# A change to a kernel

A Trainium2 kernel in raw Bass. Each change is traced through the code before it is run; then its result is given, and at the end why.

## The inputs

From the reference program:

~~~python
D_MODEL = 1024
BATCH = 1
SEQ = 256
DEPTH = 2
N_ATTN_HEADS = 8
HEAD_DIM = 64
ATTN_WIDTH = N_ATTN_HEADS * HEAD_DIM
CONV_WIDTH = D_MODEL - ATTN_WIDTH
CONV_GROUPS = 8
MIX_WIDTH = ATTN_WIDTH + CONV_WIDTH
CONV_KERNEL = 31
IDX_HEADS = 8
IDX_DIM = 64
TOPK_KEYS = 256
ROPE_THETA = 500000.0
ROPE_DIM = HEAD_DIM // 4
Q_BLOCK = 128
PEER_HEADS = 8
PEER_KEYS = 128
PEER_EXPERTS = PEER_KEYS * PEER_KEYS
PEER_QDIM = 256
PEER_TOPK = 16
PEER_BLOCK = 128
NORM_EPS = 1e-6
IN_SIZES = (ATTN_WIDTH, ATTN_WIDTH, ATTN_WIDTH, IDX_HEADS * IDX_DIM, IDX_DIM, IDX_HEADS, 2 * CONV_WIDTH)
IN_COLS = 3 * ATTN_WIDTH + IDX_HEADS * IDX_DIM + IDX_DIM + IDX_HEADS + 2 * CONV_WIDTH
kernel_name = "hymba_dsa_conformer_peer_trunk"
F32 = jnp.float32
_drawn_inputs = setup_inputs
def setup_inputs(seed: int = 0) -> dict:
    key = jax.random.key(seed)
    ks = jax.random.split(key, 24)
    n = jax.random.normal
    L, D = DEPTH, D_MODEL
    x = n(ks[0], (BATCH, SEQ, D), F32)
    c = n(ks[1], (BATCH, D), F32)
    positions = jnp.broadcast_to(jnp.arange(SEQ, dtype=jnp.int32)[None, :], (BATCH, SEQ))
    w_ada = n(ks[2], (L, D, 6 * D), F32) * (0.5 * D ** -0.5)
    b_ada = n(ks[3], (L, 6 * D), F32) * 0.02
    w_in = n(ks[4], (L, D, IN_COLS), F32) * D ** -0.5
    q_norm_g = 1.0 + 0.02 * n(ks[5], (L, HEAD_DIM), F32)
    k_norm_g = 1.0 + 0.02 * n(ks[6], (L, HEAD_DIM), F32)
    idx_k_ln_g = 1.0 + 0.02 * n(ks[7], (L, IDX_DIM), F32)
    idx_k_ln_b = 0.02 * n(ks[8], (L, IDX_DIM), F32)
    conv_dw = n(ks[9], (L, CONV_KERNEL, CONV_WIDTH), F32) * CONV_KERNEL ** -0.5
    conv_b = 0.02 * n(ks[10], (L, CONV_WIDTH), F32)
    conv_ln_g = 1.0 + 0.02 * n(ks[11], (L, CONV_WIDTH), F32)
    conv_ln_b = 0.02 * n(ks[12], (L, CONV_WIDTH), F32)
    out_g_attn = 1.0 + 0.02 * n(ks[13], (L, ATTN_WIDTH), F32)
    out_g_conv = 1.0 + 0.02 * n(ks[14], (L, CONV_WIDTH), F32)
    w_out = n(ks[15], (L, MIX_WIDTH, D), F32) * MIX_WIDTH ** -0.5
    peer_wq = n(ks[16], (L, D, PEER_HEADS * PEER_QDIM), F32) * D ** -0.5
    peer_sub_keys = n(ks[17], (L, PEER_HEADS, 2, PEER_KEYS, PEER_QDIM // 2), F32) * (PEER_QDIM // 2) ** -0.5
    peer_u = n(ks[18], (L, PEER_EXPERTS, D), F32) * D ** -0.5
    peer_v = n(ks[19], (L, PEER_EXPERTS, D), F32) * PEER_HEADS ** -0.5
    return {"x": x, "c": c, "positions": positions, "w_ada": w_ada, "b_ada": b_ada,
            "w_in": w_in, "q_norm_g": q_norm_g, "k_norm_g": k_norm_g,
            "idx_k_ln_g": idx_k_ln_g, "idx_k_ln_b": idx_k_ln_b, "conv_dw": conv_dw,
            "conv_b": conv_b, "conv_ln_g": conv_ln_g, "conv_ln_b": conv_ln_b,
            "out_g_attn": out_g_attn, "out_g_conv": out_g_conv, "w_out": w_out,
            "peer_wq": peer_wq, "peer_sub_keys": peer_sub_keys, "peer_u": peer_u,
            "peer_v": peer_v}
def setup_inputs(seed=0):
    import zlib
    import numpy as np
    out = dict(_drawn_inputs(seed))
    spreads = {}
    factors = {'q_norm_g': 6.37,
     'k_norm_g': 6.756,
     'idx_k_ln_g': 2.854,
     'idx_k_ln_b': 3.391,
     'conv_b': 3.435,
     'conv_ln_g': 4.477,
     'conv_ln_b': 4.922,
     'out_g_attn': 5.047,
     'out_g_conv': 4.95}
    for name, (base, spread) in spreads.items():
        noise = np.random.default_rng([zlib.crc32(name.encode()), seed]).standard_normal(out[name].shape)
        drawn = base * np.exp(spread * noise) if base else spread * noise
        out[name] = __import__('jax').numpy.asarray(drawn.astype(out[name].dtype))
    for name, factor in factors.items():
        out[name] = (out[name] * factor).astype(out[name].dtype)
    return out
~~~

## The kernel

This version passes the check below. Parts that the changes do not touch are left out, as marked.

~~~python
from contextlib import ExitStack
import numpy as np
import concourse.bass as bass
from concourse import mybir
F32 = mybir.dt.float32
I32 = mybir.dt.int32
U32 = mybir.dt.uint32
ALU = mybir.AluOpType
ACT = mybir.ActivationFunctionType
AX = mybir.AxisListType
P = 128
NORM_EPS = 1e-6
# ... lines 13 to 16 left out
RING = 4
WSLOTS = 4
SLOTS = 13
HB, YB = 4, 6
CONV_BANK, PV_BANK = 6, 7
PARTS = 4
class Chain:
# ... lines 24 to 26 left out
        self(ins, wait=False)
# ... lines 28 to 31 left out
    def __call__(self, ins, sem=None, wait=True):
# ... lines 33 to 36 left out
        if wait:
            self.eng.wait_ge(s, n)
CAND_ROWS = [(0, 0, 1, 16), (16, 1, 3, 8), (40, 4, 4, 4), (56, 8, 8, 1)]
NCAND = 64
# ... lines 41 to 59 stand in the diff
    steps, turn = [], None
# ... lines 61 to 68 left out
def plan():
    seq = []
    def block(*name):
        seq.append(("block", name))
    def job(*name):
        seq.append(("job", name))
    def ada(p, where):
        for kind, l, b in ada_steps(p, where):
            if kind == "ada":
                block("ada", l, b)
# ... lines 79 to 105 stand in the diff
                job("skT", p, n)
# ... lines 107 to 113 left out
        for q in range(2):
            job("mT", p, q)
# ... lines 116 to 121 stand in the diff
            job("h2T", p, q)
# ... lines 123 to 132 stand in the diff
    return seq
def trunk(nc, x, c, positions, w_ada, b_ada, w_in, q_norm_g, k_norm_g, idx_k_ln_g, idx_k_ln_b,
          conv_dw, conv_b, conv_ln_g, conv_ln_b, out_g_attn, out_g_conv, w_out, peer_wq,
          peer_sub_keys, peer_u, peer_v, out):
    _, T, D = x.shape
    L = w_ada.shape[0]
    DH = q_norm_g.shape[1]
    TAPS, CW = conv_dw.shape[1:]
    AW = out_g_attn.shape[1]
    NH = AW // DH
    NI = NH
    ROT = DH // 4
    HALF = ROT // 2
    KT = D // P
    CT = CW // P
# ... lines 148 to 163 left out
    use_at = {u: i for i, u in enumerate(uses)}
    first_halves = [u for u in uses if (u[0], 1) in use_at and u[1] == 0]
    half_count = {u: i + 1 for i, u in enumerate(first_halves)}
    with ExitStack() as ctx:
        def sb(name, shape, dt=F32):
            return ctx.enter_context(nc.sbuf_tensor(name, shape, dt))
        def sem(name):
            return ctx.enter_context(nc.semaphore(name))
        xs = sb("xs", [P, 2, D])
        rows = sb("rows", [P, SLOTS, D])
        wring = sb("wring", [P, WSLOTS, 4 * 512])
        g1 = sb("g1", [P, D])
        g2 = sb("g2", [P, D])
        ln_gb = sb("ln_gb", [P, 2, CW])
        hT = sb("hT", [P, KT, P])
        hb = sb("hb", [P, D])
        pj = sb("pj", [P, 26 * DH])
        vals = sb("vals", [P, 2, AW])
        kT = sb("kT", [P, 4, T])
        kiT = sb("kiT", [P, T])
        hc = sb("hc", [P, CT, TAPS - 1 + T])
        diag_eq = sb("diag_eq", [P, 2, 8, P])
        mixed_use = sb("mixed_use", [P, 8 * 512])
        bias = sb("bias", [P, T])
# ... lines 188 to 196 left out
        ident = sb("ident", [P, P])
# ... lines 198 to 200 left out
        ones = sb("ones", [1, P])
        gain_small = sb("gain_small", [P, 4, DH])
        rope = sb("rope", [P, 2, 2, HALF])
# ... lines 204 to 209 left out
        wis = sb("wis", [P, NI])
        rs = sb("rs", [P, 16])
        halfv = sb("halfv", [P, 16])
        newt = sb("newt", [P, 16])
        bn6 = sb("bn6", [P, 6])
        mv = sb("mv", [P, 2])
        m8 = sb("m8", [P, 8])
        negm = sb("negm", [P, 2, 4])
# ... lines 218 to 238 left out
        lg = part(0, 1024).rearrange("p (b n) -> p b n", b=2)
        ex = part(1024, 1024).rearrange("p (b n) -> p b n", b=2)
        pt = part(2048, 1024).rearrange("p (b n) -> p b n", b=2)
        qT = part(3072, 512).rearrange("p (j t) -> p j t", j=4)
        qiT = part(3584, 512).rearrange("p (j t) -> p j t", j=4)
        sc = part(0, 2048).rearrange("p (g n) -> p g n", g=16)
        qpT = part(2048, 2048).rearrange("p (g t) -> p g t", g=16)
        relu = lg
        score, work = ex[:, 0, 0:T], ex[:, 1, 0:T]
        rt = pt[:, 0, :].rearrange("p (b n) -> p b n", b=2)
        sig = pt[:, 1, :]
        pjh = pj[:, :].rearrange("p (h d) -> p h d", d=DH)
        diags = diag_eq
        eq = diag_eq[:, 0, 0:4, :].rearrange("p b n -> p (b n)")
        ps = ctx.enter_context(nc.psum_tensor("ps", [P, 8, 512], F32))
        full = [sem(f"bank{b}_full") for b in range(RING)]
        free = [sem(f"bank{b}_free") for b in range(RING)]
        w_landed = [sem(f"weights_landed{s}") for s in range(WSLOTS)]
        half_used = sem("half_used")
        x_landed = [sem(f"x_landed{t}") for t in range(2)]
        c_landed = sem("c_landed")
# ... lines 260 to 265 stand in the diff
        act_step = sem("act_step")
# ... lines 267 to 270 left out
        rope_ready = sem("rope_ready")
        rope_args = sem("rope_args")
        h_ready = sem("h_ready")
        hT_ready = sem("hT_ready")
        sig_ready = sem("sig_ready")
        glu_done = sem("glu_done")
        diag_ready = sem("diag_ready")
        diag_used = sem("diag_used")
        conv_full = sem("conv_full")
        conv_taken = sem("conv_taken")
        proj_ready = sem("proj_ready")
        idx_ready = sem("idx_ready")
        idxT_ready = sem("idxT_ready")
        relu_ready = sem("relu_ready")
        relu_used = sem("relu_used")
        qk_ready = sem("qk_ready")
        qkT_ready = sem("qkT_ready")
# ... lines 288 to 294 left out
        silu_in = sem("silu_in")
        silu_done = sem("silu_done")
# ... lines 297 to 305 left out
        sel_ready = sem("sel_ready")
# ... lines 307 to 316 left out
        def bank(name):
            n = job_at[name]
            return n % RING, n // RING + 1
        def wait_full(eng, name):
            b, n = bank(name)
            eng.wait_ge(full[b], n)
            return ps[:, b, :]
# ... lines 324 to 330 left out
        def wait_row(eng, n):
            eng.wait_ge(row_landed[n % SLOTS], 16 * (n // SLOTS + 1))
        def wait_slot_free(eng, n):
            if n >= SLOTS:
                p, i = divmod(n - SLOTS, 2 * P)
                if i < P:
# ... lines 337 to 342 stand in the diff
            eng.dma_start(cw_raw[0:TAPS, :], conv_dw[l]).then_inc(small_landed[l], 16)
            eng.dma_start(cw_raw[TAPS:TAPS + 1, :], conv_b[l:l + 1, :]).then_inc(small_landed[l], 16)
            eng.dma_start(g_raw[0:4, :], out_g_attn[l, :].rearrange("(k n) -> k n", k=4)).then_inc(small_landed[l], 16)
            eng.dma_start(g_raw[4:8, :], out_g_conv[l, :].rearrange("(k n) -> k n", k=4)).then_inc(small_landed[l], 16)
            eng.dma_start(ln_gb[:, 0, :], conv_ln_g[l, :].partition_broadcast(P)).then_inc(small_landed[l], 16)
            eng.dma_start(ln_gb[:, 1, :], conv_ln_b[l, :].partition_broadcast(P)).then_inc(small_landed[l], 16)
# ... lines 349 to 351 left out
        def _(sp):
# ... lines 353 to 365 left out
            done_small = False
            for i, (name, h) in enumerate(uses):
# ... lines 368 to 374 stand in the diff
                    small_loads(sp, 1)
                    done_small = True
# ... lines 377 to 398 left out
        def _(pool):
            seq_ = Chain(pool, pool_step)
            pool.dma_start(brow[:, :], b_ada.rearrange("l (b n) -> (l b) n", n=512)).then_inc(brow_landed, 16)
# ... lines 402 to 408 stand in the diff
            seq_(pool.affine_select(out=tri[:, :], in_=tri[:, :], compare_op=ALU.is_ge, fill=NEG,
# ... lines 410 to 413 left out
            for i, first in enumerate(cand_start):
                seq_(pool.memset(row_start[:, i:i + 1], float(first)))
# ... lines 416 to 422 stand in the diff
            for p in range(PARTS):
                for k in range(P):
                    if k % 32 == 0:
                        pool.wait_ge(sel_ready, 4 * p + k // 32 + 1)
# ... lines 427 to 440 left out
        def _(pe):
# ... lines 442 to 445 left out
            def half(name, h, k=4):
                if h == 0:
                    next_is("block", name)
                i = use_at[(name, h)]
                pe.wait_ge(w_landed[i % WSLOTS], 16 * (i // WSLOTS + 1))
                return wring[:, i % WSLOTS, :].rearrange("p (k n) -> p k n", k=k)
            def open_job(*name):
                next_is("job", name)
                b, n = bank(name)
                if n > 1:
                    pe.wait_ge(free[b], n - 1)
                return b, ps[:, b, :]
            def turn4(name, srcs):
                b, o = open_job(*name)
                for i, s in enumerate(srcs):
                    n = s.shape[0]
                    ins = pe.transpose(o[:, i * n:(i + 1) * n], s, ident[0:n, 0:n])
                ins.then_inc(full[b], 1)
# ... lines 464 to 502 left out
            def proj(name, lhs):
                w = half(name, 0)
                b, o = open_job(*name)
                for h in range(2):
                    if h:
                        w = half(name, 1)
                    for j in range(4):
                        ins = pe.matmul(o, lhs[:, 4 * h + j, :], w[:, j, :], start=h + j == 0, stop=4 * h + j == 7)
                    if h == 0:
                        ins.then_inc(half_used, 1)
                ins.then_inc(full[b], 1)
            def proj_turned(block, name, rhs):
                w = [half(block, 0), half(block, 1)]
                b, o = open_job(*name)
                for i in range(4):
                    for k in range(KT):
                        ins = pe.matmul(o[:, i * P:(i + 1) * P], w[k // 4][:, k % 4, i * P:(i + 1) * P], rhs[:, k, :],
                                        start=k == 0, stop=k == KT - 1)
                        if (i, k) == (3, 3):
                            ins.then_inc(half_used, 1)
                ins.then_inc(full[b], 1)
            def conv(p, pair):
# ... lines 525 to 530 stand in the diff
                for n in (2 * pair, 2 * pair + 1):
                    ct, i0, i1 = CONV_BATCH[n]
                    cols = slice(ct * P, (ct + 1) * P)
                    if i0 == 0:
                        pe.matmul(o[:, cols], ident[0:TAPS + 1, TAPS:TAPS + 1].to_broadcast([TAPS + 1, P]),
# ... lines 536 to 542 stand in the diff
                    pe.wait_ge(diag_used, 16 * (p + 1))
                    pe.sem_inc(conv_full, 1)
            v_done = [0]
            def v_to(p, upto):
# ... lines 547 to 557 left out
                                ins.then_inc(v_used, 1)
# ... lines 559 to 601 stand in the diff
                    for i, h in enumerate(heads):
                        r = (h % 2) * DH
                        ins = pe.matmul(o[:, i * nk:(i + 1) * nk], qT[r:r + DH, h // 2, :], kT[r:r + DH, h // 2, 0:nk],
                                        start=True, stop=True)
                    ins.then_inc(full[b], 1)
                def values(n):
                    _, heads, nk = HEAD_SETS[n]
# ... lines 609 to 614 left out
                    ins.then_inc(pv_full, 1)
# ... lines 616 to 642 stand in the diff
                for q in range(2):
                    turn4(("mT", p, q), [hb[:, (4 * q + i) * P:(4 * q + i + 1) * P] for i in range(4)])
# ... lines 645 to 650 stand in the diff
                pe.wait_ge(spread_ready, p + 1)
                if p:
                    pe.wait_ge(y_taken, p)
                if p + 1 < PARTS:
                    pe.wait_ge(conv_taken, p + 2)
                    pe.wait_ge(pv_taken, p + 2)
                v_done[0] = 0
            def second(p):
# ... lines 659 to 671 left out
                def subkeys(b_):
                    pe.wait_ge(qpT_ready, 4 * p + b_ + 1)
                    b, o = open_job("s", p, b_)
                    for i in range(4):
                        g = 4 * b_ + i
                        ins = pe.matmul(o[:, i * NK:(i + 1) * NK], qpT[:, g, :], skT[:, g, :], start=True, stop=True)
                    ins.then_inc(full[b], 1)
# ... lines 679 to 688 stand in the diff
                turn4(("eT", p), [expert[:, :]])
                v_to(p - 1, 32)
            stage_at = {}
            for where in STAGE_PLACES:
# ... lines 693 to 699 stand in the diff
            for p in range(PARTS):
# ... lines 701 to 709 left out
        def _(act):
            seq_ = Chain(act, act_step)
            n_stage = [0]
            def evac(name, dst, sem_done, src=None):
                o = wait_full(act, name)
                b, n = bank(name)
                act.copy(dst, o if src is None else src(o)).then_inc(free[b], 1)
                if sem_done is not None:
                    act.wait_ge(free[b], n)
                    act.sem_inc(sem_done, 1)
            def evac_scaled(name, q, sem_done, scale, shift=None):
                o = wait_full(act, name)
                b, n = bank(name)
                for i in range(4):
                    k = 4 * q + i
                    ins = act.activation(hT[:, k, :], o[:, i * P:(i + 1) * P], ACT.Identity,
                                         bias=0.0 if shift is None else shift[:, k:k + 1], scale=scale[:, k:k + 1])
# ... lines 727 to 733 stand in the diff
                    b, n = bank(name)
                    if kind == "adaT" and b_ in ROW_BLOCKS:
                        g, ready = (g1, g1_ready) if b_ < 6 else (g2, g2_ready)
                        act.copy(g[:, 512 * (b_ % 2):512 * (b_ % 2) + 512], o).then_inc(free[b], 1)
                        act.wait_ge(free[b], n)
                        act.sem_inc(ready, 1)
                    elif kind == "adaT":
                        act.copy(modcol[:, l, b_ // 2, 4 * (b_ % 2):4 * (b_ % 2) + 4], o[:, 0:P:32]).then_inc(free[b], 1)
                        act.wait_ge(free[b], n)
                    else:
                        act.copy(stages[:, n_stage[0] % 2, :], o[:, 0:P]).then_inc(free[b], 1)
# ... lines 745 to 817 stand in the diff
                    if n == ns[-1]:
                        ada(p, "S")
# ... lines 820 to 832 stand in the diff
                    evac_scaled(("h2T", p, q), q, h2T_ready, modcol[:, l, 4, :], modcol[:, l, 3, :])
                def scores(b_):
# ... lines 835 to 854 stand in the diff
                if p + 1 < PARTS:
# ... lines 856 to 861 left out
        def _(dve):
            seq_ = Chain(dve, dve_step)
            tt, ts, stt = dve.tensor_tensor, dve.tensor_scalar, dve.scalar_tensor_tensor
            def rsqrt(last, width):
                seq_(last)
                v, y, s = halfv[:, 0:width], rs[:, 0:width], newt[:, 0:width]
                seq_(ts(y.bitcast(I32), v.bitcast(I32), -0.5, SEED, ALU.mult, ALU.add))
                for _ in range(3):
                    if width == 1:
                        seq_(stt(s, y, v, y, ALU.mult, ALU.mult))
                    else:
                        seq_(tt(s, y, y, ALU.mult))
                        seq_(tt(s, s, v, ALU.mult))
                    seq_(stt(y, s, 1.5, y, ALU.subtract, ALU.mult))
            def give(ins, name):
                b, n = bank(name)
                ins.then_inc(free[b], 1)
                dve.wait_ge(free[b], n)
# ... lines 880 to 959 left out
            def first(p):
                l, t = divmod(p, 2)
                def more_dots(n):
                    dots_to(p - 1, dotted[0] + n)
# ... lines 964 to 966 left out
                else:
# ... lines 968 to 974 stand in the diff
                ki = pjh[:, 24, :]
# ... lines 976 to 981 left out
                if p == 0:
# ... lines 983 to 989 stand in the diff
                seq_(tt(sq, qk, qk, ALU.mult))
                seq_(dve.tensor_reduce(halfv[:, 0:16], sq, AX.X, ALU.add))
                rsqrt(ts(halfv[:, 0:16], halfv[:, 0:16], 0.5 / DH, 0.5 * NORM_EPS, ALU.mult, ALU.add), 16)
                seq_(tt(qk, qk, rs[:, 0:16].unsqueeze(2).to_broadcast([P, 16, DH]), ALU.mult))
# ... lines 994 to 1004 stand in the diff
                    name = ("S", l, n)
# ... lines 1006 to 1011 left out
# ... lines 1012 to 1043 stand in the diff
                seq_(tt(ha.rearrange("p (h d) -> p h d", d=DH), ps[:, PV_BANK, :].rearrange("p (h d) -> p h d", d=DH),
# ... lines 1045 to 1153 left out
            for p in range(PARTS):
# ... lines 1155 to 1159 left out
                coefficients(p)
# ... lines 1161 to 1167 stand in the diff
def kernel(**inputs):
# ... lines 1169 to 1180 left out
~~~

## The check

Each version is built for the chip and then run in the instruction-level simulator with its race detector on. The run must end, and the outputs must be finite and agree with the reference within bounds. A version can fail by a data race, a semaphore race, a deadlock, NaN or inf, wrong values, a read of memory that it has not written, or a refusal by the build. The simulator fills memory that was never written with NaN and refuses most reads of bytes that still belong to an earlier tile.

## Change 1, to the kernel above

~~~diff
--- before.py
+++ after.py
@@ -41,19 +41,19 @@
 CONV_BATCH = [(ct, i, min(i + 8, 31)) for ct in range(4) for i in range(0, 31, 8)]
 HEAD_SETS = [(0, (0, 2, 4, 6), 128), (0, (1, 3, 5, 7), 128),
              (1, (0, 2), 256), (1, (4, 6), 256), (1, (1, 3), 256), (1, (5, 7), 256)]
-FIRST_DOTS = (0, 10, 22, 34)
 CHUNKS = [(0, 1), (2, 3, 4, 5)]
 ROW_BLOCKS = (4, 5, 10, 11)
-CONV_BETWEEN = [((1, 2, 3), (4, 5), (6,), (7,)),
-                ((1,), (2,), (3,), (4,), (5,), (6,), (7,), ())]
+CONV_BETWEEN = [(1, 2, 3), (4, 5), (6,), (7,)]
+FIRST_DOTS = (0, 10, 22, 34)
 ADA = {
     (0, "pre"): [(0, 0), (0, 1), (0, 2), (0, 3)],
     (0, "S"): [(0, 4), (0, 5)],
     (0, "mix"): [(0, 6), (0, 7), (0, 8), (0, 9)],
-    (0, "qp1"): [(1, 0), (1, 1)],
-    (0, "qp2"): [(1, 2), (1, 3)],
-    (0, "tail"): [(1, 6), (1, 7), (1, 8), (1, 9), (0, 10), (0, 11)],
+    (0, "out"): [(1, 0), (1, 1)],
+    (0, "tail"): [(1, 2), (1, 3)],
+    (1, "S"): [(0, 10), (0, 11)],
     (2, "S"): [(1, 4), (1, 5)],
+    (2, "mix"): [(1, 6), (1, 7), (1, 8), (1, 9)],
     (3, "S"): [(1, 10), (1, 11)],
 }
 def ada_steps(p, where):
@@ -79,27 +79,39 @@
             job(kind, l, b)
     for p in range(PARTS):
         l, t = divmod(p, 2)
-        ada(p, "pre")
         if t == 0:
             job("wT", l)
+        ada(p, "pre")
         for q in range(2):
             job("hT", p, q)
-        for name in ("qi", "ki", "q", "k"):
-            block(name, p)
-            job(name, p)
-        job("iT", p)
-        job("kiT", p)
-        for n in CHUNKS[t]:
-            job("dot", l, n)
-        for name in ("cg", "ca"):
-            block(name, p)
-            job(name, p)
-        job("qT", p)
-        job("kT", p)
+        if p == 0:
+            for name in ("qi", "ki", "q", "k"):
+                block(name, p)
+                job(name, p)
+            job("iT", p)
+            job("kiT", p)
+            for n in CHUNKS[t]:
+                job("dot", l, n)
+            for name in ("cg", "ca"):
+                block(name, p)
+                job(name, p)
+            job("qT", p)
+            job("kT", p)
+        else:
+            for name in ("cg", "ca", "qi", "ki", "q", "k", "v"):
+                block(name, p)
+                job(name, p)
+            job("iT", p)
+            job("kiT", p)
+            for n in CHUNKS[t]:
+                job("dot", l, n)
+            job("qT", p)
+            job("kT", p)
         ns = CHUNKS[t]
         job("S", l, ns[0])
-        block("v", p)
-        job("v", p)
+        if p == 0:
+            block("v", p)
+            job("v", p)
         if t == 0:
             block("sk", p)
             for n in range(4):
@@ -116,6 +128,7 @@
         for b in range(2):
             block("out", p, b)
             job("out", p, b)
+        ada(p, "out")
         if p:
             job("coefT", p - 1)
         for q in range(2):
@@ -123,10 +136,12 @@
         for b in range(4):
             block("wq", p, b)
             job("qp", p, b)
-            if b:
+            if p == 0:
+                job("s", p, b)
+            elif b:
                 job("s", p, b - 1)
-                ada(p, f"qp{b}")
-        job("s", p, 3)
+        if p:
+            job("s", p, 3)
         ada(p, "tail")
         job("eT", p)
     job("coefT", PARTS - 1)
@@ -260,6 +275,7 @@
         pos_landed = sem("pos_landed")
         brow_landed = sem("brow_landed")
         small_landed = [sem(f"small_landed{l}") for l in range(2)]
+        ident_made = sem("ident_made")
         consts_made = sem("consts_made")
         pool_step = sem("pool_step")
         dve_step = sem("dve_step")
@@ -337,6 +353,10 @@
                     eng.wait_ge(u_used, p * P + i + 1)
                 else:
                     eng.wait_ge(v_used, p * P + i - P + 1)
+        def tap_diag(p, n, j):
+            if p == 0 and n < SLOTS:
+                return rows[:, n, j * P:(j + 1) * P]
+            return diags[:, n % 2, j, :]
         def small_loads(eng, l):
             for i, g in enumerate((q_norm_g, k_norm_g, idx_k_ln_g, idx_k_ln_b)):
                 eng.dma_start(gain_small[:, i, :], g[l, :].partition_broadcast(P)).then_inc(small_landed[l], 16)
@@ -368,7 +388,7 @@
                 if i == WSLOTS:
                     sp.dma_start(xs[:, 0, :], x[0, 0:P, :]).then_inc(x_landed[0], 16)
                 slot = i % WSLOTS
-                if name == ("qi", 2) and not done_small:
+                if name == ("cg", 2) and not done_small:
                     sp.wait_ge(qk_ready, 2)
                     sp.wait_ge(silu_in, 2)
                     sp.wait_ge(conv_full, 2)
@@ -402,7 +422,8 @@
             seq_(pool.memset(ident[:, :], 0.0))
             seq_(pool.affine_select(out=ident[:, :], in_=ident[:, :], compare_op=ALU.not_equal, fill=1.0,
                                     base=0, pattern=[[-1, P]], channel_multiplier=1))
-            seq_(pool.memset(ones[:, :], 1.0))
+            seq_(pool.memset(ones[:, :], 1.0), ident_made)
+            small_loads(pool, 0)
             seq_(pool.iota(iota[:, :], [[1, 16]], base=0, channel_multiplier=0,
                            allow_small_or_imprecise_dtypes=True))
             seq_(pool.memset(tri[:, :], 0.0))
@@ -416,7 +437,6 @@
             seq_(pool.memset(hc[:, :, 0:TAPS - 1], 0.0), consts_made)
             pool.dma_start(posi[:, :], positions[0, :].rearrange("(a p) -> p a", p=P),
                            allow_slow_non_contiguous=True).then_inc(pos_landed, 16)
-            small_loads(pool, 0)
             pool.dma_start(xs[:, 1, :], x[0, P:2 * P, :]).then_inc(x_landed[1], 16)
             u_rows = peer_u.rearrange("l n d -> (l n) d")
             v_rows = peer_v.rearrange("l n d -> (l n) d")
@@ -525,6 +545,7 @@
                 l, t = divmod(p, 2)
                 o = ps[:, CONV_BANK, :]
                 if pair == 0:
+                    pe.wait_ge(consts_made, 1)
                     pe.wait_ge(glu_done, p + 1)
                     if p >= 2:
                         pe.wait_ge(y_taken, p - 1)
@@ -536,7 +557,7 @@
                                   cw_raw[:, cols], start=True, stop=False)
                     pe.wait_ge(diag_ready, 16 * p + n + 1)
                     for i in range(i0, i1):
-                        ins = pe.matmul(o[:, cols], hc[:, ct, t * P + i:t * P + i + P], diags[:, n % 2, i - i0, :],
+                        ins = pe.matmul(o[:, cols], hc[:, ct, t * P + i:t * P + i + P], tap_diag(p, n, i - i0),
                                         start=False, stop=i == TAPS - 1)
                     ins.then_inc(diag_used, 1)
                 if pair == 7:
@@ -559,43 +580,69 @@
                 v_done[0] = upto
             def first(p):
                 l, t = divmod(p, 2)
-                ada(p, "pre")
                 if t == 0:
                     pe.wait_ge(small_landed[l], SMALL)
                     b, o = open_job("wT", l)
                     for j in range(CT):
                         pe.transpose(o[:, 32 * j:32 * j + 32], cw_raw[:, j * P:(j + 1) * P], ident[0:32, 0:32])
                     pe.transpose(o[:, P:P + 8], g_raw[:, :], ident[0:8, 0:8]).then_inc(full[b], 1)
+                ada(p, "pre")
                 pe.wait_ge(h_ready, p + 1)
                 for q in range(2):
                     turn4(("hT", p, q), [hb[:, (4 * q + i) * P:(4 * q + i + 1) * P] for i in range(4)])
                 pe.wait_ge(hT_ready, 2 * (p + 1))
-                proj(("qi", p), hT)
-                half(("ki", p), 0, 16)
-                w = wring[:, use_at[(("ki", p), 0)] % WSLOTS, 0:KT * (DH + NI)].rearrange("p (k n) -> p k n", k=KT)
-                b, o = open_job("ki", p)
-                for k in range(KT):
-                    ins = pe.matmul(o[:, 0:DH + NI], hT[:, k, :], w[:, k, :], start=k == 0, stop=k == KT - 1)
-                ins.then_inc(full[b], 1)
-                proj(("q", p), hT)
-                proj(("k", p), hT)
-                pe.wait_ge(idx_ready, p + 1)
-                turn4(("iT", p), [pj[:, (8 + i) * P:(9 + i) * P] for i in range(4)])
-                turn4(("kiT", p), [pj[:, 12 * P:13 * P]])
-                pe.wait_ge(idxT_ready, 2 * (p + 1))
-                for n in CHUNKS[t]:
-                    _, heads, nk = HEAD_SETS[n]
-                    b, o = open_job("dot", l, n)
-                    for i, h in enumerate(heads):
-                        r = (h % 2) * DH
-                        ins = pe.matmul(o[:, i * nk:(i + 1) * nk], qiT[r:r + DH, h // 2, :], kiT[r:r + DH, 0:nk],
-                                        start=True, stop=True)
+                def key_index():
+                    half(("ki", p), 0, 16)
+                    w = wring[:, use_at[(("ki", p), 0)] % WSLOTS, 0:KT * (DH + NI)].rearrange("p (k n) -> p k n", k=KT)
+                    b, o = open_job("ki", p)
+                    for k in range(KT):
+                        ins = pe.matmul(o[:, 0:DH + NI], hT[:, k, :], w[:, k, :], start=k == 0, stop=k == KT - 1)
                     ins.then_inc(full[b], 1)
-                proj_turned(("cg", p), ("cg", p), hT)
-                proj_turned(("ca", p), ("ca", p), hT)
-                pe.wait_ge(qk_ready, p + 1)
-                turn4(("qT", p), [pj[:, i * P:(i + 1) * P] for i in range(4)])
-                turn4(("kT", p), [pj[:, (4 + i) * P:(5 + i) * P] for i in range(4)])
+                def index_dots():
+                    for n in CHUNKS[t]:
+                        _, heads, nk = HEAD_SETS[n]
+                        b, o = open_job("dot", l, n)
+                        for i, h in enumerate(heads):
+                            r = (h % 2) * DH
+                            ins = pe.matmul(o[:, i * nk:(i + 1) * nk], qiT[r:r + DH, h // 2, :], kiT[r:r + DH, 0:nk],
+                                            start=True, stop=True)
+                        ins.then_inc(full[b], 1)
+                if p == 0:
+                    proj(("qi", p), hT)
+                    key_index()
+                    proj(("q", p), hT)
+                    proj(("k", p), hT)
+                    pe.wait_ge(idx_ready, p + 1)
+                    turn4(("iT", p), [pj[:, (8 + i) * P:(9 + i) * P] for i in range(4)])
+                    turn4(("kiT", p), [pj[:, 12 * P:13 * P]])
+                    pe.wait_ge(idxT_ready, 2 * (p + 1))
+                    index_dots()
+                    proj_turned(("cg", p), ("cg", p), hT)
+                    proj_turned(("ca", p), ("ca", p), hT)
+                    pe.wait_ge(qk_ready, p + 1)
+                    turn4(("qT", p), [pj[:, i * P:(i + 1) * P] for i in range(4)])
+                    turn4(("kT", p), [pj[:, (4 + i) * P:(5 + i) * P] for i in range(4)])
+                else:
+                    proj_turned(("cg", p), ("cg", p), hT)
+                    proj_turned(("ca", p), ("ca", p), hT)
+                    proj(("qi", p), hT)
+                    conv(p, 0)
+                    key_index()
+                    conv(p, 1)
+                    for i, name in enumerate(("q", "k", "v")):
+                        proj((name, p), hT)
+                        conv(p, 2 + i)
+                    pe.wait_ge(idx_ready, p + 1)
+                    turn4(("iT", p), [pj[:, (8 + i) * P:(9 + i) * P] for i in range(4)])
+                    turn4(("kiT", p), [pj[:, 12 * P:13 * P]])
+                    conv(p, 5)
+                    pe.wait_ge(idxT_ready, 2 * (p + 1))
+                    index_dots()
+                    conv(p, 6)
+                    pe.wait_ge(qk_ready, p + 1)
+                    turn4(("qT", p), [pj[:, i * P:(i + 1) * P] for i in range(4)])
+                    turn4(("kT", p), [pj[:, (4 + i) * P:(5 + i) * P] for i in range(4)])
+                    conv(p, 7)
                 def logits(n):
                     _, heads, nk = HEAD_SETS[n]
                     b, o = open_job("S", l, n)
@@ -616,27 +663,29 @@
                 ns = CHUNKS[t]
                 pe.wait_ge(qkT_ready, 2 * (p + 1))
                 logits(ns[0])
-                proj(("v", p), hT)
-                conv(p, 0)
+                if p == 0:
+                    proj(("v", p), hT)
+                    conv(p, 0)
                 if t == 0:
                     raw = half(("sk", p), 0, 16)
                     for n in range(4):
                         turn4(("skT", p, n), [raw[:, 4 * n + i, :] for i in range(4)])
                 pe.wait_ge(proj_ready, 5 * (p + 1))
-                taps = CONV_BETWEEN[t]
                 for i, n in enumerate(ns):
                     if n != ns[-1]:
                         logits(n + 1)
-                    for pair in taps[2 * i]:
-                        conv(p, pair)
+                    if p == 0:
+                        for pair in CONV_BETWEEN[2 * i]:
+                            conv(p, pair)
                     if i:
                         values(n - 1)
                     if i == len(ns) - 1:
                         ada(p, "S")
                     pe.wait_ge(exp_ready, 6 * l + n + 1)
                     turn4(("PT", l, n), [ex[:, n % 2, j * P:(j + 1) * P] for j in range(4)])
-                    for pair in taps[2 * i + 1]:
-                        conv(p, pair)
+                    if p == 0:
+                        for pair in CONV_BETWEEN[2 * i + 1]:
+                            conv(p, pair)
                 values(ns[-1])
                 ada(p, "mix")
                 pe.wait_ge(mixed_ready, p + 1)
@@ -645,6 +694,7 @@
                 pe.wait_ge(mixedT_ready, 2 * (p + 1))
                 for b in range(2):
                     proj(("out", p, b), hT)
+                ada(p, "out")
             def start_v(p):
                 pe.wait_ge(coef_ready, p + 1)
                 turn4(("coefT", p), [coef[:, :]])
@@ -679,10 +729,12 @@
                 for b_ in range(4):
                     proj_turned(("wq", p, b_), ("qp", p, b_), hT)
                     v_to(p - 1, 4 + 2 * b_)
-                    if b_:
+                    if p == 0:
+                        subkeys(b_)
+                    elif b_:
                         subkeys(b_ - 1)
-                        ada(p, f"qp{b_}")
-                subkeys(3)
+                if p:
+                    subkeys(3)
                 ada(p, "tail")
                 v_to(p - 1, 20)
                 pe.wait_ge(sel_ready, 4 * (p + 1))
@@ -693,7 +745,7 @@
                 for kind, l, b_ in ada_steps(*where):
                     if kind == "adaT":
                         stage_at[(l, b_)] = len(stage_at)
-            pe.wait_ge(consts_made, 1)
+            pe.wait_ge(ident_made, 1)
             pe.wait_ge(cact_made, 1)
             first(0)
             second(0)
@@ -727,7 +779,7 @@
                 ins.then_inc(free[b], 1)
                 act.wait_ge(free[b], n)
                 act.sem_inc(sem_done, 1)
-            def ada(p, where):
+            def ada(p, where, batch=None):
                 for kind, l, b_ in ada_steps(p, where):
                     name = (kind, l, b_)
                     o = wait_full(act, name)
@@ -745,73 +797,107 @@
                         act.wait_ge(free[b], n)
                         act.sem_inc(stage_ready, 1)
                         n_stage[0] += 1
+                    if batch is not None and batch < SLOTS:
+                        make_diags(p, batch)
+                        batch += 1
             def four(o):
                 return o.rearrange("p (k t) -> p k t", k=4)
-            def make_diags(p, pair):
-                for n in (2 * pair, 2 * pair + 1):
+            def make_diags(p, *batches):
+                for n in batches:
                     ct, i0, i1 = CONV_BATCH[n]
-                    if 16 * p + n >= 2:
+                    if p or n == 15:
                         act.wait_ge(diag_used, 16 * p + n - 1)
                     for i in range(i0, i1):
-                        ins = act.activation(diags[:, n % 2, i - i0, :], ident[:, :], ACT.Copy,
+                        ins = act.activation(tap_diag(p, n, i - i0), ident[:, :], ACT.Copy,
                                              scale=cwT[:, ct, i:i + 1])
                     ins.then_inc(diag_ready, 1)
             def first(p):
                 l, t = divmod(p, 2)
-                ada(p, "pre")
                 if t == 0:
                     o = wait_full(act, ("wT", l))
                     b, n = bank(("wT", l))
                     act.copy(cwT[:, :, :].rearrange("p j t -> p (j t)"), o[:, 0:CT * (TAPS + 1)])
                     act.copy(gcol[:, :], o[:, P:P + 8]).then_inc(free[b], 1)
                     act.wait_ge(free[b], n)
+                if p == 0:
+                    make_diags(p, 0, 1, 2, 3, 4)
+                    ada(p, "pre", 5)
+                    act.wait_ge(rope_args, 1)
+                    flat = rope[:, :, :, :].rearrange("p s a f -> p (s a f)")
+                    act.activation(flat, flat, ACT.Sin).then_inc(rope_ready, 1)
                 for q in range(2):
                     evac_scaled(("hT", p, q), q, hT_ready, modcol[:, l, 1, :], modcol[:, l, 0, :])
-                evac(("qi", p), pj[:, 2 * AW:3 * AW], proj_ready)
-                o = wait_full(act, ("ki", p))
-                seq_(act.mul(wis[:, :], o[:, DH:DH + NI], float(NI) ** -0.5), wait=False)
-                evac(("ki", p), pjh[:, 24, :], proj_ready, src=lambda o: o[:, 0:DH])
-                evac(("q", p), pj[:, 0:AW], proj_ready)
-                evac(("k", p), pj[:, AW:2 * AW], proj_ready)
-                evac(("iT", p), qiT, idxT_ready, src=four)
-                evac(("kiT", p), kiT[:, t * P:(t + 1) * P], idxT_ready, src=lambda o: o[:, 0:P])
-                if p:
-                    act.wait_ge(sel_ready, 4 * p)
-                make_diags(p, 0)
-                for n in CHUNKS[t]:
-                    name = ("dot", l, n)
-                    o = wait_full(act, name)
-                    b, k = bank(name)
-                    if n >= 2:
-                        act.wait_ge(relu_used, 6 * l + n - 1)
-                    act.activation(relu[:, n % 2, :], o, ACT.Relu, scale=float(DH) ** -0.5).then_inc(free[b], 1)
-                    act.wait_ge(free[b], k)
-                    act.sem_inc(relu_ready, 1)
-                act.activation(sig, wait_full(act, ("cg", p)), ACT.Sigmoid).then_inc(sig_ready, 1)
-                b, n = bank(("cg", p))
-                act.wait_ge(sig_ready, p + 1)
-                act.sem_inc(free[b], 1)
-                evac(("qT", p), qT, qkT_ready, src=four)
-                evac(("kT", p), kT[:, :, t * P:(t + 1) * P], qkT_ready, src=four)
-                evac(("v", p), vals[:, t, :], proj_ready)
+                def key_index():
+                    o = wait_full(act, ("ki", p))
+                    seq_(act.mul(wis[:, :], o[:, DH:DH + NI], float(NI) ** -0.5), wait=False)
+                    evac(("ki", p), pjh[:, 24, :], proj_ready, src=lambda o: o[:, 0:DH])
+                def rectify():
+                    for n in CHUNKS[t]:
+                        name = ("dot", l, n)
+                        o = wait_full(act, name)
+                        b, k = bank(name)
+                        if n >= 2:
+                            act.wait_ge(relu_used, 6 * l + n - 1)
+                        act.activation(relu[:, n % 2, :], o, ACT.Relu, scale=float(DH) ** -0.5).then_inc(free[b], 1)
+                        act.wait_ge(free[b], k)
+                        act.sem_inc(relu_ready, 1)
+                def sigmoid():
+                    act.activation(sig, wait_full(act, ("cg", p)), ACT.Sigmoid).then_inc(sig_ready, 1)
+                    b, n = bank(("cg", p))
+                    act.wait_ge(sig_ready, p + 1)
+                    act.sem_inc(free[b], 1)
+                if p == 0:
+                    evac(("qi", p), pj[:, 2 * AW:3 * AW], proj_ready)
+                    key_index()
+                    evac(("q", p), pj[:, 0:AW], proj_ready)
+                    evac(("k", p), pj[:, AW:2 * AW], proj_ready)
+                    evac(("iT", p), qiT, idxT_ready, src=four)
+                    evac(("kiT", p), kiT[:, t * P:(t + 1) * P], idxT_ready, src=lambda o: o[:, 0:P])
+                    rectify()
+                    sigmoid()
+                    evac(("qT", p), qT, qkT_ready, src=four)
+                    evac(("kT", p), kT[:, :, t * P:(t + 1) * P], qkT_ready, src=four)
+                    evac(("v", p), vals[:, t, :], proj_ready)
+                    make_diags(p, 13, 14)
+                else:
+                    if p:
+                        act.wait_ge(sel_ready, 4 * p)
+                    make_diags(p, 0, 1)
+                    sigmoid()
+                    evac(("qi", p), pj[:, 2 * AW:3 * AW], proj_ready)
+                    make_diags(p, 2, 3)
+                    key_index()
+                    make_diags(p, 4, 5)
+                    evac(("q", p), pj[:, 0:AW], proj_ready)
+                    make_diags(p, 6, 7)
+                    evac(("k", p), pj[:, AW:2 * AW], proj_ready)
+                    make_diags(p, 8, 9)
+                    evac(("v", p), vals[:, t, :], proj_ready)
+                    make_diags(p, 10, 11)
+                    evac(("iT", p), qiT, idxT_ready, src=four)
+                    evac(("kiT", p), kiT[:, t * P:(t + 1) * P], idxT_ready, src=lambda o: o[:, 0:P])
+                    make_diags(p, 12, 13)
+                    rectify()
+                    make_diags(p, 14, 15)
+                    evac(("qT", p), qT, qkT_ready, src=four)
+                    evac(("kT", p), kT[:, :, t * P:(t + 1) * P], qkT_ready, src=four)
                 if t == 0:
-                    make_diags(p, 1)
                     for n in range(4):
                         evac(("skT", p, n), skT[:, 4 * n:4 * n + 4, :].rearrange("p g n -> p (g n)"), skT_ready)
-                    make_diags(p, 2)
-                    make_diags(p, 3)
-                else:
-                    make_diags(p, 1)
+                def silu():
+                    act.wait_ge(silu_in, p + 1)
+                    act.activation(hb[:, AW:D], hb[:, AW:D], ACT.Silu).then_inc(silu_done, 1)
+                if p:
+                    silu()
                 ns = CHUNKS[t]
-                taps = CONV_BETWEEN[t]
-                for i, n in enumerate(ns):
+                for n in ns:
                     _, heads, nk = HEAD_SETS[n]
                     act.wait_ge(logits_ready, 6 * l + n + 1)
                     if n >= 2:
                         wait_full(act, ("PT", l, n - 2))
-                    for j, h in enumerate(heads):
-                        ins = act.activation(ex[:, n % 2, j * nk:(j + 1) * nk], lg[:, n % 2, j * nk:(j + 1) * nk],
-                                             ACT.Exp, bias=negm[:, n % 2, j:j + 1], scale=float(DH) ** -0.5,
+                    for i, h in enumerate(heads):
+                        ins = act.activation(ex[:, n % 2, i * nk:(i + 1) * nk], lg[:, n % 2, i * nk:(i + 1) * nk],
+                                             ACT.Exp, bias=negm[:, n % 2, i:i + 1], scale=float(DH) ** -0.5,
                                              accum_out=rsum[:, h:h + 1])
                         seq_(ins, sem=exp_part, wait=h == heads[-1])
                     act.sem_inc(exp_ready, 1)
@@ -820,13 +906,14 @@
                     if n >= 2:
                         act.wait_ge(pv_full, 6 * l + n - 1)
                     evac(("PT", l, n), pt[:, n % 2, :], ptT_ready)
-                    for pair in taps[2 * i + 1] + (taps[2 * i + 2] if i + 1 < len(ns) else ()):
-                        make_diags(p, pair)
+                if p == 0:
+                    make_diags(p, 15)
                 ada(p, "mix")
-                act.wait_ge(silu_in, p + 1)
-                act.activation(hb[:, AW:D], hb[:, AW:D], ACT.Silu).then_inc(silu_done, 1)
+                if p == 0:
+                    silu()
                 for q in range(2):
                     evac_scaled(("mT", p, q), q, mixedT_ready, gcol)
+                ada(p, "out")
             def second(p):
                 l, t = divmod(p, 2)
                 for q in range(2):
@@ -835,20 +922,19 @@
                     evac(("s", p, b_), sc[:, 4 * b_:4 * b_ + 4, :].rearrange("p g n -> p (g n)"), s_ready)
                 for b_ in range(4):
                     evac(("qp", p, b_), qpT[:, 4 * b_:4 * b_ + 4, :].rearrange("p g t -> p (g t)"), qpT_ready)
-                    if b_:
+                    if p == 0:
+                        scores(b_)
+                    elif b_:
                         scores(b_ - 1)
-                        ada(p, f"qp{b_}")
-                scores(3)
+                if p:
+                    scores(3)
                 ada(p, "tail")
                 act.wait_ge(gexp_in, p + 1)
                 g = gate[:, p % 2, :, :].rearrange("p h k -> p (h k)")
                 act.activation(g, g, ACT.Exp).then_inc(gexp_done, 1)
             act.wait_ge(c_landed, 16)
             act.activation(cact[:, :], ccol[:, :], ACT.Silu).then_inc(cact_made, 1)
-            act.wait_ge(rope_args, 1)
-            flat = rope[:, :, :, :].rearrange("p s a f -> p (s a f)")
-            act.activation(flat, flat, ACT.Sin).then_inc(rope_ready, 1)
-            act.wait_ge(consts_made, 1)
+            act.wait_ge(ident_made, 1)
             first(0)
             second(0)
             for p in range(PARTS):
@@ -968,7 +1054,17 @@
                     dve.wait_ge(x_landed[t], 16)
                 rsqrt(half_mean_square(xs[:, t, :], D, hb[:, :]), 1)
                 seq_(ts(hb[:, :], xs[:, t, :], rs[:, 0:1], None, ALU.mult), h_ready)
-                more_dots(10)
+                def glu():
+                    dve.wait_ge(sig_ready, p + 1)
+                    name = ("ca", p)
+                    o = wait_full(dve, name).rearrange("p (j t) -> p j t", j=CT)
+                    at = TAPS - 1 + t * P
+                    give(tt(hc[:, :, at:at + P], o, sig.rearrange("p (j t) -> p j t", j=CT), ALU.mult), name)
+                    dve.sem_inc(glu_done, 1)
+                if p:
+                    more_dots(16)
+                    glu()
+                    more_dots(14)
                 if t == 0:
                     dve.wait_ge(small_landed[l], SMALL)
                 dve.wait_ge(proj_ready, 5 * p + 2)
@@ -983,7 +1079,7 @@
                     dve.wait_ge(rope_ready, 1)
                 seq_(rotate(t, 16, NI + 1))
                 seq_(dve.tensor_copy(pjh[:, 25, :], pjh[:, 24, :]), idx_ready)
-                more_dots(10)
+                more_dots(20)
                 dve.wait_ge(proj_ready, 5 * p + 4)
                 sq = hb[:, :].rearrange("p (h d) -> p h d", d=DH)
                 qk = pjh[:, 0:16, :]
@@ -994,11 +1090,26 @@
                 v4 = pj[:, 0:2 * AW].rearrange("p (s h d) -> p s h d", s=2, d=DH)
                 seq_(tt(v4, v4, gain_small[:, 0:2, :].unsqueeze(2).to_broadcast([P, 2, NH, DH]), ALU.mult))
                 seq_(rotate(t, 0, 16), qk_ready)
-                more_dots(6)
+                more_dots(14)
                 index_scores(l, t)
                 more_dots(2)
                 select(t)
-                more_dots(6)
+                more_dots(8)
+                hv = hb[:, AW:D]
+                def conv_norm():
+                    dve.wait_ge(conv_full, p + 1)
+                    o = ps[:, CONV_BANK, :]
+                    seq_(dve.bn_stats(bn6[:, :], o))
+                    seq_(dve.bn_aggr(mv[:, :], bn6[:, :]))
+                    rsqrt(ts(halfv[:, 0:1], mv[:, 1:2], 0.5, 0.5 * NORM_EPS, ALU.mult, ALU.add), 1)
+                    seq_(ts(hv, o, mv[:, 0:1], rs[:, 0:1], ALU.subtract, ALU.mult), conv_taken)
+                    seq_(tt(hv, hv, ln_gb[:, 0, :], ALU.mult))
+                    seq_(tt(hv, hv, ln_gb[:, 1, :], ALU.add), silu_in)
+                if p:
+                    conv_norm()
+                    more_dots(3)
+                else:
+                    glu()
                 def logits(n):
                     _, heads, nk = HEAD_SETS[n]
                     nh = len(heads)
@@ -1012,32 +1123,17 @@
                     seq_(ts(negm[:, n % 2, 0:nh], gmx[:, n % 2, 0:nh], -float(DH) ** -0.5, None, ALU.mult),
                          logits_ready)
                 ns = CHUNKS[t]
-                dve.wait_ge(sig_ready, p + 1)
-                name = ("ca", p)
-                o = wait_full(dve, name).rearrange("p (j t) -> p j t", j=CT)
-                at = TAPS - 1 + t * P
-                give(tt(hc[:, :, at:at + P], o, sig.rearrange("p (j t) -> p j t", j=CT), ALU.mult), name)
-                dve.sem_inc(glu_done, 1)
                 logits(ns[0])
-                more_dots(4)
                 logits(ns[1])
-                for n in ns[2:]:
-                    more_dots(4)
-                    logits(n)
-                more_dots(10)
-                dve.wait_ge(conv_full, p + 1)
-                o = ps[:, CONV_BANK, :]
-                seq_(dve.bn_stats(bn6[:, :], o))
-                seq_(dve.bn_aggr(mv[:, :], bn6[:, :]))
-                rsqrt(ts(halfv[:, 0:1], mv[:, 1:2], 0.5, 0.5 * NORM_EPS, ALU.mult, ALU.add), 1)
-                hv = hb[:, AW:D]
-                seq_(ts(hv, o, mv[:, 0:1], rs[:, 0:1], ALU.subtract, ALU.mult), conv_taken)
-                seq_(tt(hv, hv, ln_gb[:, 0, :], ALU.mult))
-                seq_(tt(hv, hv, ln_gb[:, 1, :], ALU.add), silu_in)
-                more_dots(4)
+                if p == 0:
+                    conv_norm()
                 dve.wait_ge(silu_done, p + 1)
                 rsqrt(half_mean_square(hv, CW, gy[:, :]), 1)
                 seq_(ts(hv, hv, rs[:, 0:1], None, ALU.mult))
+                for n in ns[2:]:
+                    more_dots(3)
+                    logits(n)
+                more_dots(8)
                 dve.wait_ge(pv_full, 6 * l + (2 if t == 0 else 6))
                 seq_(dve.reciprocal(rinv[:, :], rsum[:, :]))
                 ha = hb[:, 0:AW]
@@ -1161,7 +1257,7 @@
                 if p + 1 < PARTS:
                     second(p + 1)
             take_y(PARTS - 1)
-STAGE_PLACES = [(p, where) for p in range(PARTS) for where in ("pre", "S", "mix", "qp1", "qp2", "qp3", "tail")]
+STAGE_PLACES = [(p, where) for p in range(PARTS) for where in ("pre", "S", "mix", "out", "tail")]
 _INS = ["x", "c", "positions", "w_ada", "b_ada", "w_in", "q_norm_g", "k_norm_g", "idx_k_ln_g",
         "idx_k_ln_b", "conv_dw", "conv_b", "conv_ln_g", "conv_ln_b", "out_g_attn", "out_g_conv",
         "w_out", "peer_wq", "peer_sub_keys", "peer_u", "peer_v"]
~~~

### Trace

1. The hunks, in order.
 - `CONV_BETWEEN` becomes one flat list. `ADA` moves its blocks to "out", "tail", (1,"S") and (2,"mix").
 - `plan()` puts wT before "pre". Parts 1 to 3 run cg, ca, qi, ki, q, k, v, iT, kiT, dots, qT, kT. Part 0 runs `s` right after each `qp`.
 - There is a new semaphore `ident_made`. `tap_diag` puts part 0's batches 0-12 in `rows`.
 - `small_loads(eng, 1)` fires at ("cg",2). Pool runs `small_loads(pool, 0)` early.
 - PE: `conv` waits `consts_made`, and `first` and `second` are reordered.
 - ACT: `ada(..., batch)`, `make_diags(p, *batches)`, the Sin and the Silu move.
 - DVE: `glu` and `conv_norm` move, and the dot counts grow. `STAGE_PLACES` follows.

2. Does the job order agree on plan, PE and ACT? Part 0: wT, pre, hT, then the old order up to the out jobs, on all three. Part 1, PE: cg, ca, qi, ki, q, k, v, iT, kiT, dots 2-5, qT, kT, S, the same as the plan. ACT evacuates cg, qi, ki, q, k, v, iT, kiT, dots, qT, kT, and DVE takes ca. "out" follows the out jobs on PE and the mT evacuation on ACT. "tail" follows s3 on both. `STAGE_PLACES` has pre, S, mix, out, tail, so stage numbers match execution order.

3. Are modulation blocks ready in time? `hT` of part 2 needs layer 1 blocks 0-3: (0,"out") gives 0 and 1, (0,"tail") gives 2 and 3. `h2T` of part 2 reads `modcol[:, l, 4]` and `[3]`, blocks 6-9, from (2,"mix"). g2 of layer 0 (blocks 10, 11) arrives in part 1's S. `take_y` of part 0 waits `g2_ready` 2, so y of part 0 is taken later than that production. Every block is still listed once.

4. Part 0's diagonals. `make_diags(p, 0, 1, 2, 3, 4)`, then `ada(p, "pre", 5)`: four blocks, an ada and an adaT step each, eight steps, so batches 5 to 12, with `batch < SLOTS` stopping at 13. Then 13 and 14, then 15: sixteen `diag_ready` increments in order. A batch of eight taps ends at column 8*128 = 1024 = D, in bounds; the last batch of each ct has seven.

5. Can a gathered row overwrite a diagonal PE still reads? Pool's first gather waits `sel_ready` 1, raised by DVE in `second(0)`. DVE's `conv_norm` has waited `conv_full` 1, which PE raises after `pe.wait_ge(diag_used, 16 * (p + 1))`. All sixteen batches have then been read. The same chain covers ACT's writes, since PE waited `diag_ready` before reading them.

6. Batches 13, 14, 15 use diags slots 1, 0, 1. Only 15 reuses a slot: `if p or n == 15` waits `diag_used` 14, meaning batches 0-13 are consumed. PE reaches this with pair 6, before PT 1; ACT makes 15 after evacuating PT 1; PE then runs pair 7. Part 1 batch 0 waits 15 and batch 1 waits 16, both right.

7. Could part 0 hang in `conv_norm`? DVE issues logits 0 and 1 first, so both exps, PT 0, PT 1 and batch 15 proceed, and pair 7 raises `conv_full`. ACT's Silu waits after the mix steps, and PE's mix follows values(1), which needs nothing from Silu. No cycle.

8. Part 1's interlock by numbers. ACT makes 0 and 1 (`diag_used` 15, 16), sigmoid, qi, then 2 and 3 (17, 18). PE issues qi then conv 0, giving 18. ki, then 4 and 5 need 20 from conv 1, issued after ki. q, k and v repeat the pattern: 6 and 7 need 22 from conv 2, 10 and 11 need 26 from conv 4 after v. iT and kiT, then 12 and 13 need 28 from conv 5. PE's dots wait only for idxT, already signalled. rectify, then 14 and 15 need 30 from conv 6, issued after the dots. qT, kT, conv 7 follow. DVE's `glu` waits `sig_ready`, which stands ahead of any batch needing conv 0. All close.

9. Does rectify's `relu_used` wait block DVE? DVE needs `proj_ready` 5p+4; qi, ki, q, k have been evacuated by then, with v fifth. DVE reaches `qk_ready` and `index_scores` without PE's conv 6. Closed.

10. Early sigmoid writes `pt[:, 1]`, which aliases `qpT` columns. ACT first does `act.wait_ge(sel_ready, 4 * p)`: DVE's selection consumed all scores, so PE's subkeys have read `qpT`. The same wait guards `eq` in `diag_eq` slot 0. Part 0's `glu` reads sig before DVE's logits allow PT 1 to overwrite it.

11. `hc` halo: Pool's zeros are guarded by `pe.wait_ge(consts_made, 1)` in pair 0. Part 2's `glu` rewrites columns 30-157, of which part 1's conv reads 128-157; DVE waited `conv_full` 2 first. `CONV_BANK` in part 2 waits `y_taken` 1; in part 1 it waits `glu_done` 2, after DVE's read of bank 6.

12. Each ct's bias matmul starts its group after the previous ct ended; other jobs sit in banks 0-3. The Trainium skill says a start clears the bits of its own bank and quadrants only, so interleaving projections is harmless.

13. `ident_made` follows the `ones` memset in Pool's chain, so ident is complete. PE and ACT read ident, ones and DMA-fed tensors before conv 0. Hidden constants read by DVE have their waits among left-out lines that did not change.

14. `small_loads(eng, 1)` overwrites cw_raw, gains and ln_gb after `qk_ready` 2, `silu_in` 2, `conv_full` 2. PE's wT of part 2 waits for them; sync gets there needing only halves from earlier parts. No cycle.

15. Part 2's skT: the fourth needs S0's bank, freed by DVE's first logits after `conv_norm`. PE raised `conv_full` before S. ACT evacuates skT before waiting `silu_in`, and DVE waits `silu_done` only after logits 1. Closed.

16. The printed `more_dots` calls add 85 in part 2 and 91 in parts 1 and 3, below 128. Their u rows need only `sel_ready` and v rows used in the earlier second half. Whether DVE's hidden logits lines touch `hb`, now live in parts 1-3, is left out; the printed destination is `negm`.

17. No printed line yields a fault. The riskiest new access is part 0's diagonals in `rows`, closed by `pe.wait_ge(diag_used, 16 * (p + 1))` before `conv_full`. A pass is forecast, with residual risk in the left-out lines.

Verdict before the run: it passes the check (chance of passing: 83 in 100).

### Result

The version passed the check. It also gave the right result on a Trainium2 chip.

## Why change 1 passed

A near version deadlocked:

~~~text
DeadlockException: Deadlock detected!
simulate(): machine quiescent with 51 timeline(s) still parked — deadlock:
  core 0 I-103: parked on SemWait { wait: SyncWait { sync_type: semaphore, id: 112, ant_name: Some("half_used"), wait_mode: sem_ge_imm, wait_value: Some(11), wait_reg: None }, receive_overhead_ns: 0 }
  core 0 I-11220: parked on SemWait { wait: SyncWait { sync_type: semaphore, id: 101, ant_name: Some("bank1_full"), wait_mode: sem_ge_imm, wait_value: Some(8), wait_reg: None }, receive_overhead_ns: 7 }
[cut]
~~~

From that version to this one:

~~~diff
--- before.py
+++ after.py
@@ -859,5 +859,5 @@
                     evac(("kT", p), kT[:, :, t * P:(t + 1) * P], qkT_ready, src=four)
                     evac(("v", p), vals[:, t, :], proj_ready)
-                    make_diags(p, 13, 14, 15)
+                    make_diags(p, 13, 14)
                 else:
                     if p:
@@ -907,4 +907,6 @@
                         act.wait_ge(pv_full, 6 * l + n - 1)
                     evac(("PT", l, n), pt[:, n % 2, :], ptT_ready)
+                if p == 0:
+                    make_diags(p, 15)
                 ada(p, "mix")
                 if p == 0:
~~~

The weakest place is part 0's last diagonal batch. Batch 15 shares diags slot 1 with batch 13, so `if p or n == 15` waits for `diag_used` 14, which PE reaches only in pair 6. PE runs that pair after the four skT jobs, `logits(1)`, pairs 1 to 3, PT 0 and pairs 4 and 5, and those jobs need ACT to evacuate skT and compute the first exp. The version that passed calls `make_diags(p, 15)` after the loop over `ns`, when ACT has done all of that.

The near version called `make_diags(p, 13, 14, 15)` before the skT evacuations. PE had finished only pair 0, two batches, so ACT waited for 14 while PE waited for ACT.

The message names `half_used` 11 and `bank1_full` 8, not that pair. Assuming eight "pre" steps and S 1 next after skT, count 8 of bank 1 is job 29. That is the second S of part 0: PE cannot open it until skT 0, job 25, leaves bank 1, and DVE likely waits for it. `half_used` 11 is likely the weight loader behind the stalled PE.

The rule comes from the code: an engine's program order must not put a wait ahead of work that the awaited signal needs.

The trace in hindsight. Steps 6 and 7 decided it: `diag_used` 14 is met in pair 6, and batch 15 stands after PT 1. Two side claims are false and harmless. Step 8, "PE's dots wait only for idxT": each dot also passes `open_job`, which waits for its bank; in part 1 those banks held k, v, iT and kiT, all evacuated earlier. Step 16, "need only `sel_ready` and v rows used": from u row 13 of a part on, a slot also waits for `u_used`, met by DVE's earlier dots. Its counts 85 and 91 recount correctly as sums of the printed `more_dots` calls; whether `dotted[0]` starts above zero, as `FIRST_DOTS` suggests, is in left-out lines, so they need not be the totals reached. The eight steps in step 4, the `sel_ready` producer in step 5 and `index_scores` in step 9 rested on left-out lines, and step 16 left open the hidden logits lines on `hb`; the simulator and chip results show no harm there.

To carry over. When production into a reused buffer slot is hoisted in one engine's program, find the consumer step that meets its wait, and check that every job ahead of that step needs nothing the producer issues after the wait.
